# A change to a kernel

A Trainium2 kernel in raw Bass. Each change is traced through the code before it is run; then its result is given, and at the end why.

## The inputs

From the reference program:

~~~python
D_MODEL = 1024
BATCH = 1
SEQ = 1024
DEPTH = 1
D_MIX = D_MODEL
NSA_HEADS = 8
NSA_KV_HEADS = 2
NSA_HEAD_DIM = 64
NSA_WIDTH = NSA_HEADS * NSA_HEAD_DIM
NSA_KV_WIDTH = NSA_KV_HEADS * NSA_HEAD_DIM
CMP_LEN = 32
CMP_STRIDE = 16
CMP_HIDDEN = 2 * NSA_HEAD_DIM
SLC_BLOCK = 64
SLC_TOPN = 16
WINDOW = 512
Q_BLOCK = 128
HG_HEADS = 4
HG_KEY_DIM = 128
HG_VAL_DIM = 128
HG_WIDTH = HG_HEADS * HG_VAL_DIM
HG_CHUNK = 64
ROPE_THETA = 500000.0
ROT_DIM = NSA_HEAD_DIM // 4
D_FF = 4 * D_MODEL
EPS = 1e-6
NEG = -1e30
IN_SPLITS = (NSA_WIDTH, NSA_KV_WIDTH, NSA_KV_WIDTH, NSA_KV_WIDTH, NSA_KV_WIDTH,
             NSA_KV_WIDTH, NSA_KV_WIDTH, NSA_HEADS * 3,
             HG_HEADS * HG_KEY_DIM, HG_HEADS * HG_KEY_DIM, HG_WIDTH, HG_WIDTH)
D_IN = sum(IN_SPLITS)
kernel_name = 'hymba_nsa_hgrn2_block'
_drawn_inputs = setup_inputs
def setup_inputs(seed: int = 0) -> dict:
    key = jax.random.key(seed)
    ks = jax.random.split(key, 18)
    f32 = jnp.float32
    def w(k, shape, fan_in):
        return jax.random.normal(k, shape, f32) * fan_in ** -0.5
    def gain(k, shape):
        return 1.0 + 0.02 * jax.random.normal(k, shape, f32)
    L = DEPTH
    return {
        'x': jax.random.normal(ks[0], (BATCH, SEQ, D_MODEL), f32),
        'attn_norm': gain(ks[1], (L, D_MODEL)),
        'w_in': w(ks[2], (L, D_MODEL, D_IN), D_MODEL),
        'q_norm': gain(ks[3], (L, NSA_HEAD_DIM)),
        'k_norm': gain(ks[4], (L, NSA_HEAD_DIM)),
        'cmp_pe_k': 0.02 * jax.random.normal(ks[5], (L, CMP_LEN, NSA_HEAD_DIM), f32),
        'cmp_w1_k': w(ks[6], (L, CMP_LEN * NSA_HEAD_DIM, CMP_HIDDEN), CMP_LEN * NSA_HEAD_DIM),
        'cmp_w2_k': w(ks[7], (L, CMP_HIDDEN, NSA_HEAD_DIM), CMP_HIDDEN),
        'cmp_pe_v': 0.02 * jax.random.normal(ks[8], (L, CMP_LEN, NSA_HEAD_DIM), f32),
        'cmp_w1_v': w(ks[9], (L, CMP_LEN * NSA_HEAD_DIM, CMP_HIDDEN), CMP_LEN * NSA_HEAD_DIM),
        'cmp_w2_v': w(ks[10], (L, CMP_HIDDEN, NSA_HEAD_DIM), CMP_HIDDEN),
        'nsa_out_norm': gain(ks[11], (L, NSA_WIDTH)),
        'hgrn_lb': 0.5 * jax.random.normal(ks[12], (L + 1, HG_HEADS * HG_KEY_DIM), f32),
        'hgrn_out_norm': gain(ks[13], (L, HG_VAL_DIM)),
        'w_out': w(ks[14], (L, D_MIX, D_MODEL), D_MIX),
        'mlp_norm': gain(ks[15], (L, D_MODEL)),
        'w_mlp_in': w(ks[16], (L, D_MODEL, D_FF), D_MODEL),
        'w_mlp_out': w(ks[17], (L, D_FF, D_MODEL), D_FF),
    }
def setup_inputs(seed=0):
    import zlib
    import numpy as np
    out = dict(_drawn_inputs(seed))
    spreads = {}
    factors = {'attn_norm': 3.052,
     'q_norm': 7.249,
     'k_norm': 8.0,
     'cmp_pe_k': 47.903,
     'nsa_out_norm': 36.96,
     'hgrn_out_norm': 7.829,
     'mlp_norm': 11.148,
     'cmp_pe_v': 8.0}
    for name, (base, spread) in spreads.items():
        noise = np.random.default_rng([zlib.crc32(name.encode()), seed]).standard_normal(out[name].shape)
        drawn = base * np.exp(spread * noise) if base else spread * noise
        out[name] = __import__('jax').numpy.asarray(drawn.astype(out[name].dtype))
    for name, factor in factors.items():
        out[name] = (out[name] * factor).astype(out[name].dtype)
    return out
~~~

## The kernel

This version passes the check below. Parts that the changes do not touch are left out, as marked.

~~~python
import numpy as np
import concourse.bass as bass
from concourse import mybir
F32 = mybir.dt.float32
F32R = mybir.dt.float32r
BF16 = mybir.dt.bfloat16
I32 = mybir.dt.int32
ALU = mybir.AluOpType
ACT = mybir.ActivationFunctionType
AX = mybir.AxisListType.X
P = 128
S = 1024
D = 1024
NT = S // P
# ... lines 15 to 22 left out
HH = 4
FF = 4096
BW = 512
# ... lines 26 to 28 left out
NSAW = 1304
# ... lines 30 to 32 left out
LEVELS = [64, 32, 16, 8, 4, 2, 1]
# ... lines 34 to 36 left out
def constants():
# ... lines 38 to 42 left out
    eye = np.eye(P, dtype=np.float32)
# ... lines 44 to 52 left out
    tree = np.zeros((P, (len(LEVELS) + 1) * P), np.int32)
# ... lines 54 to 59 left out
class Steps:
    def __init__(self, sem):
        self.sem, self.base, self.n = sem, 0, 0
    def mark(self, ins):
        self.n += 1
        return ins.then_inc(self.sem, 1)
    def now(self):
        return self.base + self.n
    def wait(self, eng):
        eng.wait_ge(self.sem, self.now())
    def enter(self, trip, per):
        self.start, self.per = self.base + self.n, per
        self.base, self.n = trip * per + self.start, 0
    def leave(self, trips):
        assert self.n == self.per, (self.n, self.per)
        self.base, self.n = self.start + trips * self.per, 0
class Items:
# ... lines 77 to 83 left out
        self.per_head = len(self.items) // 2
        self.groups, self.of = [], {}
# ... lines 86 to 117 left out
        self.banks, self.before = [], []
        for j, (kind, _, _, tiles) in enumerate(self.items):
# ... lines 120 to 128 left out
    def pair(self, j):
        hh, k = divmod(j, self.per_head)
# ... lines 131 to 133 left out
    def _prep(self, hh):
        self.prep[hh] = [len(self.groups), len(self.groups) + 1]
        for half in range(2):
            self.groups.append(dict(item=None, hh=hh, half=half, n=4))
PREP_AT = 9
NEXT_AT = 27
FIRST = 10
PT_SLOTS = 10
P_SLOTS = 4
AHEAD = 3
# ... lines 144 to 151 stand in the diff
    at = {"small": 197376}
    base = (nc.sbuf_base + 31) // 32 * 32
    def sb(name, shape, dt, offset=None):
        if offset is None:
            n = 2 if dt == BF16 else 4
            for k in shape[1:]:
                n *= k
            n = (n + 31) // 32 * 32
            offset = at["small"]
            at["small"] += n
        return nc.alloc_sbuf_tensor_at(name, list(shape), dt, offset=base + offset)
# ... lines 163 to 168 left out
    NSA_AT, FM_AT, HV_AT = 90112, 131840, 164608
    nsa = sb("nsa", [P, NT, NSAW], F32, NSA_AT)
    fm = sb("hgrn_qf", [P, 2, NT, HH, P], F32, FM_AT)
    hv = sb("hgrn_vg", [P, 2, NT, HH * P], F32, HV_AT)
# ... lines 173 to 178 left out
    hsum, hrs_a, hrs_t, hrstd = (sb(n, [P, NT, 20], F32, HV_AT + 11264 + 640 * i)
                                 for i, n in enumerate(("h_sums", "h_rsqrt_a", "h_rsqrt_t", "h_rstd")))
# ... lines 181 to 185 left out
    probs = sb("probs", [P, P_SLOTS, S], F32, 65536)
    pT = sb("probs_T", [P, PT_SLOTS, BW], F32, 40960)
    masks = sb("masks", [P, 3 * P], BF16, 61440)
    cmask = sb("cmask", [P, NT * NCP], BF16, 62464)
# ... lines 190 to 209 stand in the diff
    h1_L = sb("hidden_low", [P, 4, S], F32R, NSA_AT + 16384)
    relu = sb("relu", [P, 4, BW], F32, HV_AT)
    relu2 = sb("relu_squared", [P, 4, BW], F32, HV_AT + 8192)
    junk2 = sb("squares2", [P, 2, D], F32, HV_AT + 16384)
    gain2 = sb("mlp_gain", [P, D], F32, HV_AT + 24576)
    rope = sb("rope", [P, NT, 16], F32)
    eye = sb("eye", [P, P], F32)
# ... lines 217 to 220 left out
    ssq, rs_a, rs_t, rstd = (sb(n, [P, 64], F32) for n in ("sums_of_squares", "rsqrt_a", "rsqrt_t", "rstd"))
# ... lines 222 to 236 left out
    ps = nc.alloc_psum_tensor("ps", [P, 8, BW], F32)
    ps_bf = None
    def sem(name):
        return nc.alloc_semaphore(name)
# ... lines 241 to 251 left out
    rows_ready = sem("rows_ready")
# ... lines 253 to 277 left out
    t_full = sem("t_full")
# ... lines 279 to 281 left out
    max_done = sem("max_done")
    exp_done = sem("exp_done")
    csum_done = sem("csum_done")
    pv_done = sem("pv_done")
# ... lines 286 to 313 stand in the diff
    ysum_ready = sem("ysum_ready")
    mix_step = sem("mix_step")
    res_out = sem("residual_out")
    wo_full = sem("w_out_full")
# ... lines 318 to 327 left out
    def stand_alone(eng):
        eng.sem_inc(waits_passed[eng is nc.vector])
    chunk_no = {"sp": 0, "pool": 0, "pe": 0}
    def load_chunk(eng, n, j, src, width=BW, first=False):
        if not first:
            eng.wait_ge(w_split, n + j - RING + 1)
        eng.dma_start(w_raw[:, j % RING, 0:width], src).then_inc(w_loaded[j % RING], 16)
    def split_chunk(eng, n, n4, j, width=BW, first=False):
# ... lines 336 to 342 left out
        eng.tensor_tensor(w_low[:, s, 0:width], w_raw[:, s, 0:width],
                          w_high[:, s, 0:width].bitcast(F32), ALU.subtract).then_inc(w_split, 1)
    def three_passes(out_ap, a_hl, b_hl, first, last):
        ins = None
# ... lines 347 to 387 left out
    def high_half(act, r, n, j, t):
        act.wait_ge(rowsT_done, 16 * r + n + 1)
        nc.scalar.activation(hT_slice(HT_H, j, t), bank4(n % 4), ACT.Copy).then_inc(rows_high, 1)
    def low_half(dve, r, n, j, t):
        dve.wait_ge(rows_high, 16 * r + n + 1)
        nc.vector.tensor_tensor(hT_slice(HT_L, j, t), bank4(n % 4), hT_slice(HT_H, j, t).bitcast(F32),
                                ALU.subtract).then_inc(rows_low, 1)
# ... lines 395 to 404 left out
    def cols_of(a, b):
        return [x[:, a:b] for x in norm_bufs]
    def table_for(act, func):
        act.activation(unused[:], eps[:], func)
    def root_act(act, bufs, width):
        sums, _, log, root = bufs
        n = roots["act"] = roots["act"] + 1
        act.activation(log, sums, ACT.Ln, bias=eps[:, 0:1], scale=1.0 / width).then_inc(logs_ready, 1)
        act.wait_ge(logs_ready, n)
        act.activation(root, log, ACT.Exp, scale=-0.5).then_inc(root_ready, 1)
    def root_dve(dve, bufs, width):
        n = roots["dve"] = roots["dve"] + 1
        dve.wait_ge(root_ready, n)
        sums, a, t, r = bufs
        vnorm.mark(dve.tensor_scalar(a, sums, 1.0 / width, EPS, ALU.mult, ALU.add))
        vnorm.mark(dve.tensor_tensor(t, r, r, ALU.mult))
        vnorm.wait(dve)
        vnorm.mark(dve.tensor_tensor(t, t, a, ALU.mult))
        vnorm.wait(dve)
        vnorm.mark(dve.tensor_scalar(t, t, -0.5, 1.5, ALU.mult, ALU.add))
        vnorm.wait(dve)
        vnorm.mark(dve.tensor_tensor(r, r, t, ALU.mult))
        vnorm.wait(dve)
# ... lines 428 to 437 left out
    it = Items()
    def key_stack(tensor, m):
        return tensor[:, m // 4, (m // 2) % 2, (m % 2) * BW:(m % 2 + 1) * BW]
    def stack_half(pe, m, slot, half):
        for q in range(4):
            ins = nc.tensor.transpose(ps[:, T_BANK + m % 2, q * P:(q + 1) * P],
                                      stage[:, slot, 4 * half + q, :, :].rearrange("p a d -> p (a d)"), eye[:])
        ins.then_inc(t_full, 1)
    def scores_view(j):
        w = len(it.items[j][3]) * P
        b = it.banks[j]
        return ps[:, b[0], 0:w] if w <= BW else ps[:, b[0]:b[0] + 2, 0:w // 2]
    def pt_free(eng, m, ib):
        n = it.groups[m]["ptn"] - PT_SLOTS
# ... lines 452 to 460 stand in the diff
    hgain = nsa[:, 0, KW0:KW0 + P]
    junk_mix = [nsa[:, 5 + i, KC0:KC0 + BW] for i in range(2)]
    w_in0 = w_in[0]
    blocks = [(2 * BW, TAIL), (0, BW), (BW, BW), (HQ0, BW), (HQ0 + BW, BW), (HI0, BW), (HI0 + BW, BW)]
    W_OUT_AT = 8 * len(blocks)
    MLP_AT = W_OUT_AT + 16
    with nc.Block() as block:
        @block.sync
        def _(sp):
            for t in range(NT):
                sp.dma_start(x_in[:, t, :], x[0, t * P:(t + 1) * P, :]).then_inc(x_loaded[t], 16)
            for j in range(KC):
                load_chunk(sp, 0, j, w_in0[j * P:(j + 1) * P, 2 * BW:NSAW], TAIL, first=j < RING)
            for pair, col0 in enumerate((0, HQ0, HI0)):
                if pair == 2:
                    sp.wait_ge(prep_done, 1)
                    for kv, w in enumerate((cmp_w1_k, cmp_w1_v)):
                        sp.dma_start(w1[:, kv, :, :], w[0].rearrange("(s p) h -> p s h", p=P)).then_inc(c2_loaded, 16)
                with sp.Fori(0, 2) as i:
                    n = (i + (1 + 2 * pair)) * KC
                    for j in range(KC):
                        load_chunk(sp, n, j, w_in0[j * P:(j + 1) * P, bass.ds(i * BW + col0, BW)])
            sp.wait_ge(w_used, 8 * len(blocks))
            sp.dma_start(masks[:], c_masks.bitcast(BF16)).then_inc(m_loaded, 16)
            sp.dma_start(cmask[:], c_cmask.bitcast(BF16)).then_inc(m_loaded, 16)
            sp.wait_ge(o_free, 72)
            sp.dma_start(tree[:, :, :].rearrange("p n t -> p (n t)"), c_tree).then_inc(t_loaded, 16)
            sp.dma_start(ngain, nsa_out_norm[0].partition_broadcast(P)).then_inc(g_loaded, 16)
            sp.dma_start(hgain, hgrn_out_norm[0].partition_broadcast(P)).then_inc(g_loaded, 16)
# ... lines 490 to 496 stand in the diff
            sp.wait_ge(rows_ready, 2 * NT)
            sp.dma_start(gain2[:], mlp_norm[0].partition_broadcast(P)).then_inc(g2_loaded, 16)
            with sp.Fori(0, NF) as i:
                for j in range(KC):
                    load_chunk(sp, i * 16 + MLP_AT, j, w_mlp_in[0, j * P:(j + 1) * P, bass.ds(i * BW, BW)])
                for j in range(KC):
                    half, fc = divmod(j, 4)
                    load_chunk(sp, i * 16 + MLP_AT, KC + j,
                               w_mlp_out[0, bass.ds(i * BW + fc * P, P), half * BW:(half + 1) * BW])
            for t in range(NT):
                sp.wait_ge(res_out, 16 * (NF + 1) - NT + t + 1)
                sp.dma_start(out[0, t * P:(t + 1) * P, :], x1[:, t, :]).then_inc(out_sent, 16)
            sp.wait_ge(out_sent, 16 * NT)
        @block.gpsimd
        def _(pool):
# ... lines 512 to 520 left out
            def stage_head(n, slot, src):
                pool.tensor_copy(stage[:, slot, :, :, :], src.unsqueeze(2).to_broadcast([P, NT, 2, DK])).then_inc(stage_ready, 1)
            pool.wait_ge(hid_full, 2)
            for n in range(4):
                if n >= 2:
                    pool.wait_ge(t_full, 2 * (n - 1))
                col = (KS0, KW0)[n // 2] + (n % 2) * DK
                stage_head(n, n % 2, nsa[:, :, col:col + DK])
            pool.wait_ge(t_full, 6)
            stage_head(4, 0, nsa[:, :, Q0:Q0 + DK])
            with pool.Fori(0, NG) as g:
                with pool.Fori(0, 2) as pr:
                    trip = g * 2 + pr
                    pool.wait_ge(t_full, trip * len(it.groups) + FIRST)
                    stand_alone(pool)
# ... lines 536 to 570 stand in the diff
                for j in range(16):
                    split_chunk(pool, i * 16 + MLP_AT, i * 4 + MLP_AT // RING, j)
        @block.scalar
        def _(act):
            for dst, src in ((rope[:, :, :], c_rope.rearrange("(t p) c -> p t c", p=P)), (eye[:], c_eye),
# ... lines 576 to 582 left out
                act.dma_start(dst, src).then_inc(c_loaded, 16)
# ... lines 584 to 615 left out
            act.activation(gates[:, :, :], nsa[:, :, GT0:NSAW], ACT.Sigmoid).then_inc(gates_done, 1)
# ... lines 617 to 624 left out
            act.activation(pairs[:, :, :, S // 2:], pe_rows, ACT.Copy).then_inc(smallT_out, 1)
            act.activation(lb[:, 0:2, :].rearrange("p a h -> p (a h)"), ps[:, 0, 64:64 + 2 * HH], ACT.Copy).then_inc(smallT_out, 1)
            act.wait_ge(hid_step, 3)
            act.activation(lb[:, 2:4, :], lb[:, 2:4, :], ACT.Exp).then_inc(lb_exp, 1)
# ... lines 629 to 631 left out
            for kv in range(2):
                act.wait_ge(hid_full, kv + 1)
                act.activation(cbias[:, kv:kv + 1], hid_all[kv][:, 0, CW - 1:CW], ACT.Copy).then_inc(cb_ready, 1)
# ... lines 635 to 639 left out
                if kv == 0:
                    act.activation(kc[:, :, :].rearrange("p g n -> p (g n)"), ps[:, 0, 0:P], ACT.Copy).then_inc(cmp_out, 1)
            act.wait_ge(pool_set, 2)
            for a in range(2):
                act.activation(vc[a * DK:(a + 1) * DK, a, :, :].rearrange("p g d -> p (g d)"),
                               ps[a * DK:(a + 1) * DK, 7, 0:P], ACT.Copy).then_inc(cmp_out, 1)
            for i, func in enumerate((ACT.Copy, ACT.Silu)):
                for t in range(NT):
                    evacuate(t, i + 5, hv[:, i, t, :], func)
            for m in range(8):
                act.wait_ge(t_full, m + 1)
                act.activation(key_stack(KS_H, m), ps[:, T_BANK + m % 2, :], ACT.Copy).then_inc(t_act, 1)
# ... lines 652 to 657 stand in the diff
                def prep(hh):
                    for half, m in enumerate(it.prep[hh]):
                        act.wait_ge(t_full, tb + (m + 1))
                        act.activation(QT[:, hh, half * BW:(half + 1) * BW], ps[:, T_BANK + m % 2, :], ACT.Copy).then_inc(t_act, 1)
                def exponentials(j):
                    kind, hh, t, tiles = it.items[j]
                    act.wait_ge(max_done, ib + (j + 1))
                    act.wait_ge(t_full, tb + (it.of[j - P_SLOTS][-1] + 1 if j >= P_SLOTS else 0))
                    if kind == "cmp":
                        act.activation(probs[:, j % P_SLOTS, 0:BW], cdiff[:], ACT.Exp).then_inc(exp_done, 1)
                        return
                    if j in (P_SLOTS, it.per_head + P_SLOTS):
# ... lines 670 to 675 left out
                    act.activation(o, sv, ACT.Exp, bias=negmax[:, j:j + 1],
                                   accum_out=rsums[:, hh, t, int(kind == "win"):int(kind == "win") + 1]).then_inc(exp_done, 1)
# ... lines 678 to 680 left out
                for j in range(len(it.items)):
                    if j in (PREP_AT, NEXT_AT):
                        prep(int(j == PREP_AT))
                    for m in it.of[j]:
                        if it.groups[m]["act"]:
                            act.wait_ge(t_full, tb + (m + 1))
                            pt_free(act, m, ib)
                            n = it.groups[m]["n"] * P
                            act.activation(pT[:, it.groups[m]["pt"], 0:n], ps[:, T_BANK + m % 2, 0:n], ACT.Copy).then_inc(t_act, 1)
                    if j + 2 < len(it.items):
                        exponentials(j + 2)
            with act.Fori(0, NG) as g:
# ... lines 693 to 741 stand in the diff
                    n = NT * half + t
                    act.wait_ge(res_out, n + 1)
                    if n >= 2:
                        act.wait_ge(sum2_ready, n - 1)
                    act.activation(junk2[:, t % 2, 0:BW], x1[:, t, half * BW:(half + 1) * BW], ACT.Square,
                                   accum_out=ssq2[:, half, t:t + 1]).then_inc(sum2_ready, 1)
            act.wait_ge(sums_ready, NT + 1)
            root_act(act, cols_of(48, 48 + NT), D)
            for t in range(NT):
                high_rows(act, 2, t)
            with act.Fori(0, NF) as i:
                def high(b):
                    act.wait_ge(sqd, i * 8 + (b + 1))
                    c, half = divmod(b, 2)
                    act.activation(h1_H[:, c, half * BW:(half + 1) * BW], relu2[:, b % 4, :], ACT.Copy).then_inc(h_high, 1)
# ... lines 757 to 766 left out
        def _(dve):
            dve.wait_ge(c_loaded, 16 * NCONST)
            def rows(t):
                if t >= 2:
                    dve.wait_ge(rowsT_done, 2 * (t - 1))
                dve.scalar_tensor_tensor(row[:, t % 2, :], x_in[:, t, :], rstd[:, t:t + 1], gain_row[:],
                                         ALU.mult, ALU.mult).then_inc(rows_ready, 1)
# ... lines 774 to 839 left out
            for kv in range(2):
# ... lines 841 to 844 left out
                for a in range(2):
                    ins = dve.scalar_tensor_tensor(hid2.rearrange("p (g a n) -> p g a n", g=NG, a=2)[:, :, a, 0:NCMP],
# ... lines 847 to 860 left out
            def att_dve(g, pr):
# ... lines 862 to 881 left out
                def finalize(j):
# ... lines 883 to 902 left out
                    at_.wait(dve)
                    at_.mark(dve.tensor_tensor(c, c, gates[:, t, bass.ds(head3 + 1, 2)], ALU.mult))
                    at_.wait(dve)
                    dve.wait_ge(pv_done, ib + (j + 1))
                    dve.wait_ge(o_free, i * 18 + (hh * 9 + 1))
                    o_bank = O_BANK + it.pair(j) % 2
                    at_.mark(dve.scalar_tensor_tensor(y, ps[:, o_bank, 0:DK], coef[:, hh, t, 0:1], y, ALU.mult, ALU.add))
                    at_.wait(dve)
                    dve.scalar_tensor_tensor(y, ps[:, o_bank, DK:2 * DK], coef[:, hh, t, 1:2], y, ALU.mult, ALU.add)\
                        .then_inc(o_free, 1)
                maximum(0)
                maximum(1)
                for j in range(len(it.items)):
# ... lines 916 to 920 left out
                    if kind == "cmp":
                        dve.wait_ge(exp_done, ib + (j + 1))
                        dve.tensor_reduce(cmx[:, 1, :], probs[:, j % P_SLOTS, 0:BW].rearrange("p (t n) -> p t n", n=NCP),
                                          AX, ALU.add).then_inc(csum_done, 1)
                    for m in it.of[j]:
                        if it.groups[m]["dve"]:
                            dve.wait_ge(t_full, tb + (m + 1))
                            pt_free(dve, m, ib)
                            n = it.groups[m]["n"] * P
                            dve.tensor_copy(pT[:, it.groups[m]["pt"], 0:n], ps[:, T_BANK + m % 2, 0:n]).then_inc(t_dve, 1)
# ... lines 931 to 934 left out
                finalize(len(it.items) - 1)
            with dve.Fori(0, NG) as g:
                with dve.Fori(0, 2) as pr:
# ... lines 938 to 1003 stand in the diff
                for t in range(NT):
                    if t < 7:
                        dve.wait_ge(full, count + (t + 1))
# ... lines 1007 to 1009 left out
                    dve.tensor_tensor(xs, ps[:, t, :], xs, ALU.add).then_inc(res_out, 1)
# ... lines 1011 to 1015 left out
            dve.tensor_tensor(ssq[:, 48:48 + NT], ssq2[:, 0, :], ssq2[:, 1, :], ALU.add).then_inc(sums_ready, 1)
            root_dve(dve, cols_of(48, 48 + NT), D)
            for t in range(NT):
# ... lines 1019 to 1022 left out
                dve.scalar_tensor_tensor(row2[:, t % 2, :], x1[:, t, :], rstd[:, 48 + t:49 + t], gain2[:],
                                         ALU.mult, ALU.mult).then_inc(rows_ready, 1)
# ... lines 1025 to 1027 left out
            with dve.Fori(0, NF) as i:
                def low(b):
                    dve.wait_ge(h_high, i * 8 + (b + 1))
                    c, half = divmod(b, 2)
                    cols = slice(half * BW, (half + 1) * BW)
                    dve.tensor_tensor(h1_L[:, c, cols], relu2[:, b % 4, :], h1_H[:, c, cols].bitcast(F32), ALU.subtract)\
                        .then_inc(h_low, 1)
                for b in range(8):
                    dve.wait_ge(m1_out, i * 8 + (b + 1))
                    dve.tensor_tensor(relu2[:, b % 4, :], relu[:, b % 4, :], relu[:, b % 4, :], ALU.mult).then_inc(sqd, 1)
# ... lines 1038 to 1043 left out
        def _(pe):
# ... lines 1045 to 1109 left out
            def att_pe(g, pr):
# ... lines 1111 to 1165 left out
                def transposes(j):
                    pe.wait_ge(exp_done, ib + (j + 1))
                    for m in it.of[j]:
# ... lines 1169 to 1173 left out
                        ins.then_inc(t_full, 1)
                def outputs(j):
                    kind, hh, t, tiles = it.items[j]
                    if kind == "slc" and it.pair(j) >= 2:
                        pe.wait_ge(o_free, i * 18 + it.pair_end(it.pair(j) - 2))
                    for m in it.of[j]:
                        u = it.groups[m]
                        if u["act"]:
                            pe.wait_ge(t_act, ab + u["act_after"])
                        else:
                            pe.wait_ge(t_dve, vb + u["dve_after"])
                        for q in range(u["n"]):
                            lhs = pT[:, u["pt"], q * P:(q + 1) * P]
                            if kind == "cmp":
                                for half in range(2):
                                    t2 = 2 * q + half
                                    ins = nc.tensor.matmul(ps[:, it.banks[j][0], t2 * DK:(t2 + 1) * DK], lhs,
                                                           vc[:, half, bass.ds(g, 1), :].rearrange("p a d -> p (a d)"),
                                                           start=True, stop=True)
                            else:
                                n = u["first"] + q
                                c, v0 = (DK, VW0) if kind == "win" else (0, VS0)
                                ins = nc.tensor.matmul(ps[:, O_BANK + it.pair(j) % 2, c:c + DK], lhs, nsa[:, tiles[n], bass.ds(g * DK + v0, DK)],
                                                       start=n == 0, stop=n == len(tiles) - 1)
                    ins.then_inc(pv_done, 1)
                for j in range(AHEAD):
                    scores(j)
                for j in range(len(it.items)):
# ... lines 1202 to 1205 left out
                        scores(j + AHEAD)
                    if j:
                        outputs(j - 1)
                outputs(len(it.items) - 1)
# ... lines 1210 to 1249 stand in the diff
                j, t = divmod(n, NT)
                if j:
                    pe.wait_ge(rows_ready, NT + t + 1)
                if n >= 4:
                    pe.wait_ge(rows_low, 16 + n - 3)
                for q in range(4):
                    src = hv[:, 0, t, q * P:(q + 1) * P] if j else nsa[:, t, q * P:(q + 1) * P]
                    ins = nc.tensor.transpose(ps[:, n % 4, q * P:(q + 1) * P], src, eye[:])
# ... lines 1258 to 1307 left out
~~~

## The check

Each version is built for the chip and then run in the instruction-level simulator with its race detector on. The run must end, and the outputs must be finite and agree with the reference within bounds. A version can fail by a data race, a semaphore race, a deadlock, NaN or inf, wrong values, a read of memory that it has not written, or a refusal by the build. The simulator fills memory that was never written with NaN and refuses most reads of bytes that still belong to an earlier tile. The race detector takes semaphore waits and drains, with what follows from them, as order. Queue order serves between TensorE's matmuls and transposes, except in the row-tile case below; on another engine it does not order a compute instruction's write after an earlier compute instruction's read, whatever the distance. It also counts as data races, when nothing orders them, two engines on one PSUM bank and 32-partition quadrant, reads included; two matmuls from different row tiles of one tiling mode into one bank and quadrant; and two Pool instructions in which different Q7 cores both read or both write the same 16 partitions, the cores being counted from each operand's start partition. A wait on an engine's compute instruction covers its earlier compute instructions. Most reads of SBUF or PSUM bytes last written under another tensor's name are refused, padding included.

## Change 1, to the kernel above

~~~diff
--- before.py
+++ after.py
@@ -144,8 +144,8 @@
 S_BANKS = 4
 T_BANK = 4
 O_BANK = 6
-D_SLOTS, E_SLOTS, X_SLOTS = 4, 3, 4
-A_BANKS = (0, 1, 5, 6)
+A_RING = 6
+MERGED_BY_DVE = 8 + 16
 def program(nc, x, attn_norm, w_in, q_norm, k_norm, cmp_pe_k, cmp_w1_k, cmp_w2_k, cmp_pe_v, cmp_w1_v,
             cmp_w2_v, nsa_out_norm, hgrn_lb, hgrn_out_norm, w_out, mlp_norm, w_mlp_in, w_mlp_out,
             c_rope, c_eye, c_masks, c_cmask, c_valid, c_tree, out):
@@ -190,20 +190,13 @@
     cdiff = sb("cmp_diff", [P, BW], F32, 81920)
     stage = sb("stage", [P, 2, NT, 2, DK], F32)
     hk = sb("hgrn_k", [P, NT, BW], F32, 0)
-    hlf = sb("hgrn_logf", [P, 4, 2 * BW], F32, 16384)
-    hE = sb("hgrn_exp", [P, E_SLOTS, BW], F32, 16384)
-    hK0 = sb("hgrn_k0", [P, BW], F32, 22528)
-    hX = sb("hgrn_kq", [P, X_SLOTS, BW], F32, 24576)
-    hD = sb("hgrn_diff", [P, D_SLOTS, BW], F32, 32768)
-    tree = sb("tree_masks", [P, len(LEVELS) + 1, P], I32, 40960)
-    hA = sb("hgrn_A", [P, BW], F32, 45056)
-    hQe = sb("hgrn_qe", [P, BW], F32, 47104)
-    hKd = sb("hgrn_kend", [P, BW], F32, 49152)
-    hKT = sb("hgrn_kendT", [P, BW], F32, 51200)
-    hst = sb("hgrn_state", [P, BW], F32, 53248)
-    hDe = sb("hgrn_dend", [P, BW], F32, 55296)
-    hEe = sb("hgrn_eend", [P, 2, BW], F32, 57344)
-    hone = sb("hgrn_reset", [P, 2 * BW], F32, 61440)
+    hq = sb("hgrn_q", [P, NT, BW], F32, 16384)
+    hF = [None] + [sb(f"hgrn_f{2 << l}", [P, NT * BW >> (l + 1)], F32, 32768 + 16384 - (16384 >> l)) for l in range(6)]
+    hFe = sb("hgrn_f_chunk", [P, NT * HH], F32)
+    hKT = sb("hgrn_kT", [P, NT, BW], F32, 32768)
+    hA = sb("hgrn_A", [P, NT, BW], F32, 49152)
+    tree = sb("tree_masks", [P, len(LEVELS) + 1, P], I32, 197376)
+    hst = sb("hgrn_state", [P, 2, BW], F32, 197376 + 4096)
     x1 = sb("x1", [P, NT, D], F32, FM_AT)
     row2 = sb("mixed_rows", [P, 2, D], F32, 197376)
     h1_H = sb("hidden_high", [P, 4, S], F32R, NSA_AT)
@@ -286,28 +279,22 @@
     o_free = sem("o_free")
     att_step = sem("att_step")
     t_loaded = sem("tree_masks_loaded")
-    fill_set = sem("hgrn_fill")
-    ln_done = sem("hgrn_ln")
     k_done = sem("hgrn_one_minus_f")
-    bc_done = sem("hgrn_sums")
-    d_ready = sem("hgrn_d_ready")
-    e_half = sem("hgrn_e_half")
-    e_ready = sem("hgrn_e_ready")
-    x_ready = sem("hgrn_kq_ready")
-    k0_ready = sem("hgrn_k0_ready")
+    q1_done = sem("hgrn_q_times_f")
+    q_up = sem("hgrn_q_doubled")
+    k_up = sem("hgrn_k_doubled")
+    f_up = sem("hgrn_f_doubled")
     A_full = sem("hgrn_A_full")
-    A_merged = sem("hgrn_A_merged")
-    eb_ready = sem("hgrn_exp_sums")
-    de_ready = sem("hgrn_dend_ready")
-    ee_ready = sem("hgrn_exp_end")
-    qe_ready = sem("hgrn_qe_ready")
-    kd_ready = sem("hgrn_kend_ready")
-    KT_full = sem("hgrn_kendT_full")
-    KT_ready = sem("hgrn_kendT_ready")
-    st_full = sem("hgrn_outputs_full")
+    A_dve = sem("hgrn_A_merged_by_dve")
+    A_act = sem("hgrn_A_merged_by_act")
+    KT_full = sem("hgrn_kT_full")
+    KT_ready = sem("hgrn_kT_ready")
+    KV_full = sem("hgrn_kv_full")
+    O_full = sem("hgrn_outputs_full")
     ho_out = sem("hgrn_output_out")
     st_ready = sem("hgrn_state_ready")
     st_step = sem("hgrn_state_step")
+    gt_ready = sem("hgrn_gates_scaled")
     g_loaded = sem("mix_gains_loaded")
     g2_loaded = sem("mlp_gain_loaded")
     x2_loaded = sem("x_loaded_again")
@@ -452,9 +439,21 @@
         if n >= 0:
             old = [u for u in it.groups if u.get("ptn") == n][0]
             eng.wait_ge(pv_done, ib + (old["item"] + 1))
-    def tree_halves(ap, b):
+    def flat(ap):
+        return ap.rearrange("p c x -> p (c x)")
+    def blocks_of(ap, b):
         v = ap.rearrange("p (n c) -> p n c", c=2 * b)
         return v[:, :, 0:b], v[:, :, b:2 * b]
+    def products(l, grp):
+        if l == 0:
+            return fm[:, 1, 4 * grp:4 * grp + 4, :, :].rearrange("p c h t -> p (c h t)")
+        n = NT * BW >> l
+        return hF[l][:, grp * n // 2:(grp + 1) * n // 2]
+    def products_out(l, grp):
+        n = NT * BW >> (l + 1)
+        return (hFe if l == 6 else hF[l + 1])[:, grp * n // 2:(grp + 1) * n // 2]
+    def level_unit(l, cp):
+        return 2 * NT // 2 + 4 * l + cp
     def per_head(ap):
         return ap.rearrange("p (h t) -> p h t", h=HH)
     ngain = nsa[:, 0, KC0:KC0 + BW]
@@ -490,7 +489,9 @@
             for blk in range(2):
                 for k in range(KC):
                     if blk == 0 and k == RING:
-                        sp.wait_ge(st_ready, NT + 1)
+                        sp.wait_ge(q_up, 2)
+                        sp.wait_ge(k_up, 2)
+                        sp.wait_ge(f_up, 2)
                         for t in range(NT):
                             sp.dma_start(x1[:, t, :], x[0, t * P:(t + 1) * P, :]).then_inc(x2_loaded, 16)
                     load_chunk(sp, W_OUT_AT, blk * KC + k, w_out[0, k * P:(k + 1) * P, blk * BW:(blk + 1) * BW])
@@ -536,35 +537,26 @@
                     stage_head(None, 1, nsa[:, :, bass.ds(g * 256 + pr * 128 + DK, DK)])
                     stage_head(None, 0, nsa[:, :, bass.ds(g * 256 + pr * 128 + 2 * DK, DK)])
             pool.wait_ge(o_free, 72)
-            pool.memset(hone[:], 1.0).then_inc(fill_set, 1)
-            pool.wait_ge(fill_set, 1)
-            pool.memset(hone[:].rearrange("p (n t) -> p n t", t=P)[:, :, 0:1], 0.0).then_inc(fill_set, 1)
             for n in range(4):
                 f2 = fm[:, 1, 2 * n:2 * n + 2, :, :].rearrange("p c h t -> p (c h t)")
                 pool.tensor_scalar(hk[:, 2 * n:2 * n + 2, :].rearrange("p c x -> p (c x)"), f2, -1.0, 1.0,
                                    ALU.mult, ALU.add).then_inc(k_done, 1)
-            pool.wait_ge(bc_done, 4)
-            with pool.Fori(0, NT) as c:
-                bc = fm[:, 1, bass.ds(c, 1), :, :].rearrange("p a h t -> p (a h t)")
-                k_c = hk[:, bass.ds(c, 1), :].rearrange("p a x -> p (a x)")
-                for n, b in enumerate(LEVELS):
-                    if n >= D_SLOTS:
-                        pool.wait_ge(e_ready, c * 7 + (n - D_SLOTS + 1))
-                        stand_alone(pool)
-                    v = bc.rearrange("p (n c) -> p n c", c=2 * b)
-                    pool.tensor_tensor(hD[:, n % D_SLOTS, :].rearrange("p (n c) -> p n c", c=2 * b), v,
-                                       v[:, :, b - 1:b].to_broadcast([P, BW // (2 * b), 2 * b]), ALU.subtract)\
-                        .then_inc(d_ready, 1)
-                v = per_head(bc)
-                pool.tensor_tensor(per_head(hDe[:]), v[:, :, P - 1:P].to_broadcast([P, HH, P]), v, ALU.subtract)\
-                    .then_inc(de_ready, 1)
-                pool.wait_ge(ee_ready, c + 1)
-                stand_alone(pool)
-                pool.tensor_tensor(hKd[:], k_c, hEe[:, 1, :], ALU.mult).then_inc(kd_ready, 1)
-                pool.wait_ge(eb_ready, c + 1)
-                stand_alone(pool)
-                pool.tensor_tensor(hQe[:], fm[:, 0, bass.ds(c, 1), :, :].rearrange("p a h t -> p (a h t)"), hEe[:, 0, :],
-                                   ALU.mult).then_inc(qe_ready, 1)
+            pool.wait_ge(k_done, 4)
+            for l in range(len(LEVELS)):
+                b = 1 << l
+                for grp in range(2):
+                    pool.wait_ge(A_full, level_unit(l, 2 * grp + 1) + 1)
+                    if l:
+                        pool.wait_ge(f_up, 2 * (l - 1) + grp + 1)
+                        pool.wait_ge(k_up, 2 * (l - 1) + grp + 1)
+                    k1, _ = blocks_of(flat(hk[:, 4 * grp:4 * grp + 4, :]), b)
+                    f_ = products(l, grp).rearrange("p (n c) -> p n c", c=2 if l else 2 * b)
+                    pool.tensor_tensor(k1, k1, f_[:, :, 1:2].to_broadcast([P, 2048 // (2 * b), b]), ALU.mult)\
+                        .then_inc(k_up, 1)
+            pool.wait_ge(g_loaded, 32)
+            for c in range(NT):
+                pool.tensor_tensor(per_head(hv[:, 1, c, :]), per_head(hv[:, 1, c, :]),
+                                   hgain.unsqueeze(1).to_broadcast([P, HH, P]), ALU.mult).then_inc(gt_ready, 1)
             for j in range(16):
                 split_chunk(pool, W_OUT_AT, W_OUT_AT // RING, j)
             with pool.Fori(0, NF) as i:
@@ -652,6 +644,15 @@
             for half in range(2):
                 act.wait_ge(t_full, 8 + half + 1)
                 act.activation(QT[:, 0, half * BW:(half + 1) * BW], ps[:, T_BANK + half, :], ACT.Copy).then_inc(t_act, 1)
+            def out_act(act, c):
+                act.wait_ge(O_full, c + 1)
+                act.activation(hv[:, 0, c, :], ps[:, 2 + c % 2, :], ACT.Copy).then_inc(ho_out, 1)
+                act.wait_ge(ho_out, c + 1)
+                for h in range(HH):
+                    n = NT + HH * c + h
+                    act.wait_ge(ysum_ready, n - 1)
+                    act.activation(junk_mix[n % 2][:, 0:P], hv[:, 0, c, h * P:(h + 1) * P], ACT.Square,
+                                   accum_out=ssq[:, n:n + 1]).then_inc(ysum_ready, 1)
             def att_act(g, pr):
                 i = g * 2 + pr
                 tb, ab, ib = i * len(it.groups) + FIRST, i * it.n_act + FIRST, i * len(it.items)
@@ -693,49 +694,38 @@
                 with act.Fori(0, 2) as pr:
                     att_act(g, pr)
             act.wait_ge(o_free, 72)
-            for n in range(4):
-                f2 = fm[:, 1, 2 * n:2 * n + 2, :, :].rearrange("p c h t -> p (c h t)")
-                act.activation(hlf[:, n, :], f2, ACT.Ln).then_inc(ln_done, 1)
+            table_for(act, ACT.Ln)
             for t in range(NT):
                 if t >= 2:
                     act.wait_ge(ysum_ready, t - 1)
                 act.activation(junk_mix[t % 2], nsa[:, t, 0:BW], ACT.Square, accum_out=ssq[:, t:t + 1]).then_inc(ysum_ready, 1)
             act.wait_ge(ysum_ready, NT)
             root_act(act, cols_of(0, NT), BW)
-            with act.Fori(0, NT) as c:
-                bc = fm[:, 1, bass.ds(c, 1), :, :].rearrange("p a h t -> p (a h t)")
-                for n, b in enumerate(LEVELS):
-                    act.wait_ge(d_ready, c * 7 + (n + 1))
-                    if n >= E_SLOTS:
-                        act.wait_ge(x_ready, c * 14 + 2 * (n - E_SLOTS + 1))
-                    (d1, d2), (e1, e2) = tree_halves(hD[:, n % D_SLOTS, :], b), tree_halves(hE[:, n % E_SLOTS, :], b)
-                    act.activation(e2, d2, ACT.Exp).then_inc(e_half, 1)
-                    act.activation(e1, d1, ACT.Exp, scale=-1.0).then_inc(e_ready, 1)
-                act.wait_ge(st_ready, c + 1)
-                act.activation(hK0[:], hk[:, bass.ds(c, 1), :].rearrange("p a x -> p (a x)"), ACT.Copy).then_inc(k0_ready, 1)
-                act.wait_ge(de_ready, c + 1)
-                act.activation(hEe[:, 1, :], hDe[:], ACT.Exp).then_inc(ee_ready, 1)
-                act.activation(hEe[:, 0, :], bc, ACT.Exp).then_inc(eb_ready, 1)
+            act.wait_ge(A_dve, MERGED_BY_DVE)
+            for l in range(4, 7):
+                b = 1 << l
+                for cp in range(4):
+                    u = level_unit(l, cp)
+                    act.wait_ge(A_full, u + 1)
+                    src = ps[:, u % A_RING, :].rearrange("p (m n c) -> p m n c", n=P // (2 * b), c=b)
+                    dst = flat(hA[:, 2 * cp:2 * cp + 2, :]).rearrange("p (m n c) -> p m n c", n=P // (2 * b), c=2 * b)
+                    for n in range(P // (2 * b)):
+                        s0 = 2 * b * n
+                        ins = act.activation(dst[s0:s0 + b, :, n, b:2 * b], src[s0:s0 + b, :, n, :], ACT.Copy)
+                    ins.then_inc(A_act, 1)
+            for c in range(NT):
                 act.wait_ge(KT_full, c + 1)
-                act.activation(hKT[:], ps[:, 3, :], ACT.Copy).then_inc(KT_ready, 1)
-                act.wait_ge(st_full, c + 1)
-                act.activation(hv[:, 0, bass.ds(c, 1), :].rearrange("p a x -> p (a x)"), ps[:, 2, :], ACT.Copy)\
-                    .then_inc(ho_out, 1)
-            act.wait_ge(st_ready, NT + 1)
-            act.wait_ge(ho_out, NT)
-            for g in range(2):
-                table_for(act, ACT.Ln)
-                for t in range(4 * g, 4 * g + 4):
-                    for h in range(HH):
-                        n = NT + HH * t + h
-                        if n >= NT + 2:
-                            act.wait_ge(ysum_ready, n - 1)
-                        act.activation(junk_mix[n % 2][:, 0:P], hv[:, 0, t, h * P:(h + 1) * P], ACT.Square,
-                                       accum_out=ssq[:, n:n + 1]).then_inc(ysum_ready, 1)
-                act.wait_ge(ysum_ready, NT + 4 * HH * (g + 1))
-                root_act(act, cols_of(NT + 4 * HH * g, NT + 4 * HH * (g + 1)), P)
-                for n in range(4 * g, 4 * g + (4 if g == 0 else 12)):
-                    high_half(act, 1, n, *divmod(n, NT))
+                act.activation(hKT[:, c, :], ps[:, 6 + c % 2, :], ACT.Copy).then_inc(KT_ready, 1)
+                if c:
+                    out_act(act, c - 1)
+                if c == 5:
+                    act.wait_ge(ysum_ready, NT + 4 * HH)
+                    root_act(act, cols_of(NT, NT + 4 * HH), P)
+            out_act(act, NT - 1)
+            act.wait_ge(ysum_ready, NT + 8 * HH)
+            root_act(act, cols_of(NT + 4 * HH, NT + 8 * HH), P)
+            for n in range(16):
+                high_half(act, 1, n, *divmod(n, NT))
             table_for(act, ACT.Ln)
             for half in range(2):
                 for t in range(NT):
@@ -938,66 +928,85 @@
                     at_.enter(g * 2 + pr, 2 * (3 + 3 * NT))
                     att_dve(g, pr)
             at_.leave(4)
-            dve.wait_ge(fill_set, 2)
-            dve.wait_ge(t_full, FIRST + 4 * len(it.groups))
-            dve.memset(hA[:], 0.0)
-            dve.memset(hst[:], 0.0).then_inc(st_ready, 1)
+            dve.wait_ge(o_free, 72)
             for n in range(4):
-                f2 = fm[:, 1, 2 * n:2 * n + 2, :, :].rearrange("p c h t -> p (c h t)")
-                dve.wait_ge(ln_done, n + 1)
-                dve.wait_ge(k_done, n + 1)
-                dve.tensor_tensor_scan(f2, hone[:], hlf[:, n, :], 0.0, ALU.mult, ALU.add).then_inc(bc_done, 1)
-            dve.wait_ge(bc_done, 4)
+                f2, q2 = (fm[:, i, 2 * n:2 * n + 2, :, :].rearrange("p c h t -> p (c h t)") for i in (1, 0))
+                dve.tensor_tensor(flat(hq[:, 2 * n:2 * n + 2, :]), q2, f2, ALU.mult).then_inc(q1_done, 1)
+            dve.memset(hst[:, 0, :], 0.0).then_inc(st_ready, 1)
+            for c in range(NT):
+                dve.wait_ge(A_full, c + 1)
+                dve.tensor_tensor(per_head(hA[:, c, :]), per_head(ps[:, c % A_RING, :]),
+                                  eye[:].unsqueeze(1).to_broadcast([P, HH, P]), ALU.mult).then_inc(A_dve, 1)
             dve.wait_ge(t_loaded, 16)
-            root_dve(dve, cols_of(0, NT), BW)
-            dve.wait_ge(g_loaded, 32)
-            sst, mx = Steps(st_step), Steps(mix_step)
-            with dve.Fori(0, NT) as c:
-                sst.enter(c, HH - 1)
-                mx.enter(c, 2)
-                q_c = fm[:, 0, bass.ds(c, 1), :, :].rearrange("p a h t -> p (a h t)")
-                k_c = hk[:, bass.ds(c, 1), :].rearrange("p a x -> p (a x)")
-                def merge(u):
-                    dve.wait_ge(A_full, c * 8 + (u + 1))
-                    if u:
-                        dve.wait_ge(A_merged, c * 8 + u)
-                    stand_alone(dve)
-                    dve.copy_predicated(per_head(hA[:]), tree[:, u, :].unsqueeze(1).to_broadcast([P, HH, P]),
-                                        per_head(ps[:, A_BANKS[u % len(A_BANKS)], :])).then_inc(A_merged, 1)
-                for n, b in enumerate(LEVELS):
-                    dve.wait_ge(e_half, c * 7 + (n + 1))
-                    if n >= X_SLOTS:
-                        dve.wait_ge(A_full, c * 8 + (n - X_SLOTS + 1))
-                    x_, e_ = tree_halves(hX[:, n % X_SLOTS, :], b), tree_halves(hE[:, n % E_SLOTS, :], b)
-                    dve.tensor_tensor(x_[1], tree_halves(q_c, b)[1], e_[1], ALU.mult).then_inc(x_ready, 1)
-                    dve.wait_ge(e_ready, c * 7 + (n + 1))
-                    dve.tensor_tensor(x_[0], tree_halves(k_c, b)[0], e_[0], ALU.mult).then_inc(x_ready, 1)
-                    if n >= 2:
-                        merge(n - 2)
-                for u in range(5, 8):
-                    merge(u)
-                gt = hv[:, 1, bass.ds(c, 1), :].rearrange("p a x -> p (a x)")
-                mx.mark(dve.tensor_tensor(per_head(gt), per_head(gt), hgain.unsqueeze(1).to_broadcast([P, HH, P]), ALU.mult))
-                y = nsa[:, bass.ds(c, 1), 0:BW].rearrange("p a x -> p (a x)")
-                mx.mark(dve.scalar_tensor_tensor(y, y, rstd[:, bass.ds(c, 1)], ngain, ALU.mult, ALU.mult))
-                dve.wait_ge(st_full, c + 1)
+            mx = Steps(mix_step)
+            def y_rows(t):
+                y = nsa[:, t, 0:BW]
+                mx.mark(dve.scalar_tensor_tensor(y, y, rstd[:, t:t + 1], ngain, ALU.mult, ALU.mult))
+            for l in range(len(LEVELS)):
+                b = 1 << l
+                for grp in range(2):
+                    dve.wait_ge(A_full, level_unit(l, 2 * grp + 1) + 1)
+                    if l:
+                        dve.wait_ge(f_up, 2 * (l - 1) + grp + 1)
+                        dve.wait_ge(q_up, 2 * (l - 1) + grp + 1)
+                    else:
+                        dve.wait_ge(q1_done, 4)
+                    _, q2 = blocks_of(flat(hq[:, 4 * grp:4 * grp + 4, :]), b)
+                    f_ = products(l, grp).rearrange("p (n c) -> p n c", c=2)
+                    fb = f_ if l else f_
+                    dve.tensor_tensor(q2, q2, fb[:, :, 0:1].to_broadcast([P, 2048 // (2 * b), b]), ALU.mult)\
+                        .then_inc(q_up, 1)
+                    dve.tensor_tensor(products_out(l, grp).unsqueeze(2), f_[:, :, 0:1], f_[:, :, 1:2], ALU.mult).then_inc(f_up, 1)
+                    if l < 4:
+                        for cp in range(2 * grp, 2 * grp + 2):
+                            u = level_unit(l, cp)
+                            dve.wait_ge(A_dve, u - 3)
+                            stand_alone(dve)
+                            dst = flat(hA[:, 2 * cp:2 * cp + 2, :]).rearrange("p (m n c) -> p m n c", n=P // (2 * b), c=2 * b)
+                            msk = tree[:, 6 - l, :].rearrange("p (n c) -> p n c", c=2 * b)[:, :, b:2 * b]
+                            dve.copy_predicated(dst[:, :, :, b:2 * b], msk.unsqueeze(1).to_broadcast([P, 8, P // (2 * b), b]),
+                                                ps[:, u % A_RING, :].rearrange("p (m n c) -> p m n c", n=P // (2 * b), c=b))\
+                                .then_inc(A_dve, 1)
+                    elif l == 4 and grp == 0:
+                        root_dve(dve, cols_of(0, NT), BW)
+                        dve.wait_ge(g_loaded, 32)
+                    elif l > 4:
+                        for t in range(2):
+                            y_rows(4 * (l - 5) + 2 * grp + t)
+            sst = Steps(st_step)
+            def state(c):
+                dve.wait_ge(KV_full, c + 1)
+                dve.wait_ge(st_ready, c + 1)
+                if c:
+                    dve.wait_ge(O_full, c)
                 for h in range(HH):
                     cols = slice(h * P, (h + 1) * P)
-                    ins = dve.scalar_tensor_tensor(hst[:, cols], hst[:, cols], hEe[:, 0, (h + 1) * P - 1:(h + 1) * P],
-                                                   ps[:, 4, cols], ALU.mult, ALU.add)
+                    ins = dve.scalar_tensor_tensor(hst[:, (c + 1) % 2, cols], hst[:, c % 2, cols], hFe[:, HH * c + h:HH * c + h + 1],
+                                                   ps[:, c % 2, cols], ALU.mult, ALU.add)
                     ins.then_inc(st_ready, 1) if h == HH - 1 else sst.mark(ins)
-            sst.leave(NT)
-            mx.leave(NT)
-            mx.wait(dve)
-            for g in range(2):
-                root_dve(dve, cols_of(NT + 4 * HH * g, NT + 4 * HH * (g + 1)), P)
-                for t in range(4 * g, 4 * g + 4):
-                    o = hv[:, 0, t, :]
-                    mx.mark(dve.tensor_tensor(per_head(o), per_head(o), rstd[:, NT + HH * t:NT + HH * (t + 1)].unsqueeze(2)
-                                              .to_broadcast([P, HH, P]), ALU.mult))
-                    low_half(dve, 1, t, 0, t)
+            def out_rows(t):
+                o = hv[:, 0, t, :]
+                mx.mark(dve.tensor_tensor(per_head(o), per_head(o), rstd[:, NT + HH * t:NT + HH * (t + 1)].unsqueeze(2)
+                                          .to_broadcast([P, HH, P]), ALU.mult))
+                if t >= 4:
+                    low_half(dve, 1, 2 * (t - 4), 0, 2 * (t - 4))
+                mx.wait(dve)
+                dve.wait_ge(gt_ready, t + 1)
+                dve.tensor_tensor(o, o, hv[:, 1, t, :], ALU.mult).then_inc(rows_ready, 1)
+                if t >= 4:
+                    low_half(dve, 1, 2 * (t - 4) + 1, 0, 2 * (t - 4) + 1)
+            dve.wait_ge(f_up, 14)
+            for c in range(NT):
+                state(c)
+                if c == 6:
+                    root_dve(dve, cols_of(NT, NT + 4 * HH), P)
                     mx.wait(dve)
-                    dve.tensor_tensor(o, o, hv[:, 1, t, :], ALU.mult).then_inc(rows_ready, 1)
+                    out_rows(0)
+            for t in range(1, 4):
+                out_rows(t)
+            root_dve(dve, cols_of(NT + 4 * HH, NT + 8 * HH), P)
+            for t in range(4, NT):
+                out_rows(t)
             for t in range(NT):
                 low_half(dve, 1, NT + t, 1, t)
             def add_banks(full, count, used, half):
@@ -1210,40 +1219,66 @@
             with pe.Fori(0, NG) as g:
                 with pe.Fori(0, 2) as pr:
                     att_pe(g, pr)
-            pe.wait_ge(bc_done, 4)
-            with pe.Fori(0, NT) as c:
-                def product(u, lhs, rhs):
-                    for h in range(HH):
-                        ins = nc.tensor.matmul(ps[:, A_BANKS[u % len(A_BANKS)], h * P:(h + 1) * P], lhs(h), rhs(h),
-                                               start=True, stop=True)
+            def product(u, c, m0, w, rhs):
+                for h in range(HH):
+                    ins = nc.tensor.matmul(ps[:, u % A_RING, (m0 + h) * w:(m0 + h + 1) * w], hk[:, c, h * P:(h + 1) * P], rhs(h),
+                                           start=True, stop=True)
+                return ins
+            for c in range(NT):
+                if c % 2 == 0:
+                    pe.wait_ge(k_done, c // 2 + 1)
+                if c >= A_RING:
+                    pe.wait_ge(A_dve, c - A_RING + 1)
+                product(c, c, 0, P, lambda h: fm[:, 0, c, h, :]).then_inc(A_full, 1)
+            for l in range(len(LEVELS)):
+                b = 1 << l
+                for cp in range(4):
+                    u = level_unit(l, cp)
+                    if l == 0:
+                        pe.wait_ge(q1_done, cp + 1)
+                    elif cp % 2 == 0:
+                        pe.wait_ge(q_up, 2 * (l - 1) + cp // 2 + 1)
+                        pe.wait_ge(k_up, 2 * (l - 1) + cp // 2 + 1)
+                    old = u - A_RING + 1
+                    if old > MERGED_BY_DVE:
+                        pe.wait_ge(A_act, old - MERGED_BY_DVE)
+                    else:
+                        pe.wait_ge(A_dve, old)
+                    for c in range(2 * cp, 2 * cp + 2):
+                        ins = product(u, c, 4 * (c % 2), P // 2,
+                                      lambda h: blocks_of(hq[:, c, h * P:(h + 1) * P], b)[1])
                     ins.then_inc(A_full, 1)
-                for n in range(len(LEVELS)):
-                    pe.wait_ge(x_ready, c * 14 + 2 * (n + 1))
-                    if n >= len(A_BANKS):
-                        pe.wait_ge(A_merged, c * 8 + (n - len(A_BANKS) + 1))
-                    x_ = [hX[:, n % X_SLOTS, h * P:(h + 1) * P] for h in range(HH)]
-                    product(n, lambda h: x_[h], lambda h: x_[h])
-                pe.wait_ge(k0_ready, c + 1)
-                pe.wait_ge(A_merged, c * 8 + (8 - len(A_BANKS)))
-                product(7, lambda h: hK0[:, h * P:(h + 1) * P],
-                        lambda h: fm[:, 0, bass.ds(c, 1), h, :].rearrange("p a t -> p (a t)"))
-                pe.wait_ge(kd_ready, c + 1)
+            def kT(c):
+                if c % 4 == 0:
+                    pe.wait_ge(k_up, 12 + c // 4 + 1)
+                    pe.wait_ge(q_up, 12 + c // 4 + 1)
+                if c >= 2:
+                    pe.wait_ge(KT_ready, c - 1)
                 for h in range(HH):
-                    ins = nc.tensor.transpose(ps[:, 3, h * P:(h + 1) * P], hKd[:, h * P:(h + 1) * P], eye[:])
+                    ins = nc.tensor.transpose(ps[:, 6 + c % 2, h * P:(h + 1) * P], hk[:, c, h * P:(h + 1) * P], eye[:])
                 ins.then_inc(KT_full, 1)
-                pe.wait_ge(KT_ready, c + 1)
-                pe.wait_ge(qe_ready, c + 1)
-                pe.wait_ge(A_merged, c * 8 + 8)
+            def outputs(c):
                 pe.wait_ge(st_ready, c + 1)
-                v = [hv[:, 0, bass.ds(c, 1), h * P:(h + 1) * P].rearrange("p a x -> p (a x)") for h in range(HH)]
+                if c >= 2:
+                    pe.wait_ge(ho_out, c - 1)
                 for h in range(HH):
                     cols = slice(h * P, (h + 1) * P)
-                    nc.tensor.matmul(ps[:, 2, cols], hA[:, cols], v[h], start=True, stop=False)
-                    nc.tensor.matmul(ps[:, 2, cols], hQe[:, cols], hst[:, cols], start=False, stop=True)
+                    nc.tensor.matmul(ps[:, 2 + c % 2, cols], hA[:, c, cols], hv[:, 0, c, cols], start=True, stop=False)
+                    ins = nc.tensor.matmul(ps[:, 2 + c % 2, cols], hq[:, c, cols], hst[:, c % 2, cols], start=False, stop=True)
+                ins.then_inc(O_full, 1)
+            kT(0)
+            pe.wait_ge(A_act, 12)
+            for c in range(NT):
+                if c + 1 < NT:
+                    kT(c + 1)
+                pe.wait_ge(KT_ready, c + 1)
+                if c >= 2:
+                    pe.wait_ge(st_ready, c)
                 for h in range(HH):
                     cols = slice(h * P, (h + 1) * P)
-                    ins = nc.tensor.matmul(ps[:, 4, cols], hKT[:, cols], v[h], start=True, stop=True)
-                ins.then_inc(st_full, 1)
+                    ins = nc.tensor.matmul(ps[:, c % 2, cols], hKT[:, c, cols], hv[:, 0, c, cols], start=True, stop=True)
+                ins.then_inc(KV_full, 1)
+                outputs(c)
             pe.wait_ge(st_ready, NT + 1)
             pe.wait_ge(ho_out, NT)
             for n in range(2 * NT):
~~~

### Trace

1. Hunks in order.
 - Constants: `A_RING = 6`, `MERGED_BY_DVE = 24`.
 - Buffers: `hq`, `hF[1..6]`, `hFe`, `hKT`, `hA` (now all chunks), two `hst` slots; `tree` and `hst` move to 197376.
 - Semaphores replaced. Helpers `flat`, `blocks_of`, `products`, `products_out`, `level_unit` added.
 - SP: the reload of `x1` over `fm` waits on `q_up`, `k_up`, `f_up`.
 - Pool: `k_up` per level, then `gt_ready`.
 - ACT: `out_act`, merges of levels 4 to 6, `KT` copies, later roots.
 - DVE: `q1_done`, diagonal merge, levels, ping-pong state, `out_rows`.
 - PE: diagonal and level products on banks 0 to 5, `kT` on 6 and 7, KV on 0 and 1, outputs on 2 and 3.

2. Bytes. `hk` 0..16384, `hq` ..32768. `hF[1]` is 32768..40960, `hF[2]` ..45056, `hF[3]` ..47104, and `hF[6]` 48640..48896. `hKT` 32768..49152 covers all of `hF`. `hA` is 49152..65536. `tree` and `hst` fill 197376..205568, the 8192 bytes that `row2` takes later. `stage` is also 8192 bytes from the small area, which begins there. Allocations before `stage` are partly omitted, so its start is not certain. `hFe` adds only 128 bytes.

3. Are old attention accesses finished? Pool, SP, ACT and DVE wait on `o_free` 72; PE waits on `k_done`, which follows Pool's wait. The 72nd increment is the last finalize, which waited for the last `pv_done`. PE issues that after all transposes and scores, having waited on `exp_done`. That closes `stage` under `tree` and `hst`, and `pT` and `masks` under `hA`. DVE's removed `t_full` wait is implied by the last `pv_done`.

4. Algorithm. The diagonal uses `hk` and raw q. At level 0, `hq` is q·f, so A[2i, 2i+1] = k·q·f. After a level, `q2` (second halves) takes the first block's product and `k1` (first halves) the second's. Both are what blocks of 2b need. At l = 6 this yields q from chunk start, k to chunk end, and `hFe` with the chunk product, column `HH*c+h`. Sizes: level 0 group 2048 values make 1024 pairs; level 1 reads 1024 and makes 512; level 6 reads 32 per group and writes 16. All agree with the slices.

5. Operand waits in the levels. `level_unit` = 8 + 4l + cp. Level 0 group 0 waits `A_full` 10, group 1 waits 12; level 6 group 1 waits 36. Each covers PE's last read of those four chunks before `q2` or `k1` changes. PE at level l waits `q_up` and `k_up` 2(l-1)+grp+1; level 0 waits `q1_done` cp+1. DVE and Pool wait on their own previous count and on `f_up`, so in-place reads see finished values. Pool operands all start at partition 0, so each core keeps its own 16 partitions.

6. Bank ring. u = 6 (diagonal) waits `A_dve` 1; u = 8 waits 3; u = 14 waits 9, meaning u = 8 was merged. u = 29 has old = 24, still `A_dve`; u = 30 has old = 25, so `A_act` 1, which is u = 24. u = 35 waits `A_act` 6. DVE at level 1 group 0 needs `A_full` 14, and u = 13 needs only `A_dve` 8, so no cycle appears. At level 4, root_dve needs ACT's root, which ACT makes before waiting `A_dve` 24.

7. DVE merge. u = 8 waits `A_dve` 5 (chunks 0 and 1 done). u = 12 waits 9 (u = 8, the same chunks). Destination is [128, 8, 64/b, b], mask `tree[:, 6-l]` is b = 2^l, and PSUM 512 = 8·64. There is one PSUM input; the mask is I32, as before. The pattern has three free dimensions; the printed Pool copy into `stage` also spells three. The Trainium skill does not state a limit for this instruction.

8. ACT merge. l = 4 starts at partitions 0, 32, 64, 96 with 16 rows; l = 5 at 0 and 64 with 32; l = 6 at 0 with 64. Rows are the first halves, columns the second halves. The other `hA` entries are zero from the multiplication by `eye`. ACT waited `A_dve` 24, so DVE's writes are complete. ACT and DVE never read one unit's bank together.

9. Level matmul operands. Output is [128, 64], moving operand [128, 64/b, b] with a stride, 64 columns in both. Whether the builder compares ranks is not printed; the hardware takes start and step pairs. This stays a residual build risk. Eight `start=True` products in one bank clear only bits, not data, as the Trainium skill states on PSUM, and none of them accumulates.

10. Does `hKT` overwrite live `hF`? Chunk 0 lies in `hF[1]`; its readers are at level 1, before `q_up` 13 and `k_up` 13. Chunk 7 contains `hF[6]`, read by the `f_up` instruction after `q_up` 14, so `q_up` 14 alone would not cover it. PE calls `kT(7)` in trip c = 6, after `outputs(5)` waited `st_ready` 6. DVE reached that only after `dve.wait_ge(f_up, 14)`. PE's wait closes it: `st_ready` 6 comes from a DVE compute instruction issued after the `f_up` instruction that reads `hF[6]`, and a wait on it covers the earlier one.

11. Recurrence. c = 0: KV to bank 0, output to bank 2 with the zero `hst[0]`. State 0 waits `KV_full` 1 and `st_ready` 1 and writes `hst[1]`. c = 2: KV reuses bank 0 after `st_ready` 2; output reuses bank 2 after `ho_out` 1; state 1 overwrites `hst[0]` after `O_full` 1. c = 7: the same with 7 and 6. KV 0 first waits `A_act` 12, freeing banks 0 to 5. Within `outputs`, the first matmul of each head clears bits after the previous head's pair is complete, so no open sum is lost.

12. ACT overwrites v in `hv[:, 0, c]` after `O_full` c+1, later in PE order than KV(c). PE needs `KT_ready` c+1; ACT copies it before `out_act(c-1)` of that trip, no later. DVE's root in c = 6 needs ACT's root from trip 5; state 6 needed `KV_full` 7, which needs ACT trip 6. No cycle.

13. Norms. At c = 5 ACT has squares through chunk 4, count 28, and waits 24. The first DVE root covers rows 0 to 3, the second 4 to 7. PE transposes y after `st_ready` 9, which follows all `y_rows`. For n = 4 it needs `rows_low` 17, issued in `out_rows(4)` once ACT did n = 0. For n = 8, `rows_ready` 9 came from `out_rows(0)`. `out_rows(7)` finishes n = 6 and 7, then the final loop covers the rest.

14. Can `x1` overwrite `fm` early? `q_up` 2 follows `A_full` 12, past the eight diagonal products reading q; `k_up` 2 and `f_up` 2 cover the last reads of f. Pool's `gt_ready` waits on gains that SP sends before this loop.

15. Weighing: no race, lost wait or wrong index was found. The riskiest access is `hKT[:, 7]` over `hF[6]`, closed by PE's wait on `st_ready` 6. The remaining doubt is builder acceptance of the strided level operands and omitted allocations. The forecast is a pass.

Verdict before the run: it passes the check (chance of passing: 77 in 100).

### Result

The version passed the check.

## Why change 1 passed

A near version failed with a data race:

~~~text
RaceCondition: Single-core race (core 0)
WRITE(hgrn_A_88) without proper synchronization with prior op WRITE(hgrn_A_88) which is DVE instruction #772, but this WRITE is only synchronized with DVE instructions through #770.
Prior Instruction I-3442 : DVE CopyPredicated out=[dt.float32@hgrn_A_88_set+8:[[4096, 128], [16, 64], [1, 8]]] in=[dt.int32@tree_masks_89_set+392:[[1024, 128], [0, 8], [16, 8], [1, 8]], dt.float32@ps_set+1024:[[4096, 128], [1, 512]]]  update:S[hgrn_A_merged_by_dve]++1
[cut]
~~~

From that version to this one:

~~~diff
--- before.py
+++ after.py
@@ -702,5 +702,5 @@
             act.wait_ge(ysum_ready, NT)
             root_act(act, cols_of(0, NT), BW)
-            act.wait_ge(A_dve, 8)
+            act.wait_ge(A_dve, MERGED_BY_DVE)
             for l in range(4, 7):
                 b = 1 << l
~~~

The tightest place is `hA`, written by DVE for levels 0 to 3 and by ACT for levels 4 to 6. `act.wait_ge(A_dve, MERGED_BY_DVE)` keeps it right: the diagonal gives 8 increments and levels 0 to 3 give 16, so 24 means that u = 23 is merged.

The near version waited for 8, the diagonal only. The message's prior write has offset 8, runs of 8, mask offset 392 = 3·128 + 8 and PSUM offset 1024, which is bank 2: level 3, cp = 0, u = 20. The later writer is not named. It is likely ACT's level 4 copy for u = 24, into columns 16 to 31 of each 32 in the same chunks; columns 24 to 31 overlap the DVE pattern.

ACT's `A_full` 25 comes from PE, which waited `A_dve` 19 and `q_up` 7. DVE issues `q_up` 7 just before `f_up` 7 and the u = 20 merge, which fits "through #770" against #772.

The deciding rule is the checker's: overlapping accesses by two engines, one of them a write, need order that follows from waits and drains, over the whole access pattern. By the code's row split and tree structure, selected elements should be disjoint, but the mask contents are left out. The harm on a chip was not run.

The trace in hindsight. The forecast was right. Step 8 decided it: "ACT waited `A_dve` 24, so DVE's writes are complete" is the order whose loss broke the near version. Step 15 ranked another access, `hKT[:, 7]` over `hF[6]`, as riskiest; its closing in step 10 also recounts correctly.



Step 2 left the start of `stage` open and step 9 left open whether the builder takes the strided operands; both rested on what is not printed. The pass settles acceptance of the operands of steps 7 and 9 in this build, and shows that the checker refused none of the reused bytes. It says nothing about the chip.

To carry over. When merges into one SBUF buffer are split between two engines, count the first engine's increments through its last merge, and check that the second engine waits for that total before writing, comparing whole access patterns even where a mask selects fewer elements.
